# A change to a kernel

A Trainium2 kernel in raw Bass. Each change is traced through the code before it is run; then its result is given, and at the end why.

## The inputs

From the reference program:

~~~python
D_MODEL = 1024
BATCH = 1
SEQ = 512
DEPTH = 2
DEC_BATCH = 8
DEC_SEQ = 8
PAST_LEN = 2048
PAGE_SIZE = 128
HEAD_DIM = 64
N_MIXERS = 4
H_A = D_MODEL // (N_MIXERS * HEAD_DIM)
H_B = D_MODEL // (N_MIXERS * HEAD_DIM)
H_C = D_MODEL // (N_MIXERS * HEAD_DIM)
H_D = D_MODEL // (N_MIXERS * HEAD_DIM)
MIX_WIDTH = (H_A + H_B + H_C + H_D) * HEAD_DIM
DK_B = HEAD_DIM // 2
GLA_RANK = 16
GLA_TAU = 16.0
CHUNK = 64
Q_BLOCK = 128
ROPE_THETA = 500000.0
ROPE_DIMS = HEAD_DIM // 4
DILATIONS = ((128, 1), (512, 4), (2048, 16))
MAX_WINDOW = 2048
SB_BIAS_INIT = -6.0
D_FF = 2 * D_MODEL
EPS = 1e-6
PROJ_SIZES = (
    H_A * HEAD_DIM, H_A * HEAD_DIM, H_A * HEAD_DIM, H_A, H_A, H_A * HEAD_DIM,
    H_B * DK_B, H_B * DK_B, H_B * HEAD_DIM, H_B * HEAD_DIM, GLA_RANK,
    H_C * HEAD_DIM, H_C * HEAD_DIM, H_C * HEAD_DIM,
    H_D * HEAD_DIM, H_D * HEAD_DIM, H_D * HEAD_DIM,
)
N_IN = sum(PROJ_SIZES)
kernel_name = "hybrid_mlstm_gla_dilated_stickbreak_decoder_step"
~~~

The reference program's inputs, by name, type and shape:

~~~text
x_prompt: float32 [1, 512, 1024]
x_sample: float32 [8, 8, 1024]
cache_sb_k: float32 [2, 160, 128, 4, 64]
cache_sb_v: float32 [2, 160, 128, 4, 64]
page_table: int32 [8, 16]
cache_win_k: float32 [2, 8, 2048, 4, 64]
cache_win_v: float32 [2, 8, 2048, 4, 64]
state_mlstm_c: float32 [2, 8, 4, 64, 64]
state_mlstm_n: float32 [2, 8, 4, 64]
state_mlstm_m: float32 [2, 8, 4]
state_gla_s: float32 [2, 8, 4, 32, 64]
g_ffn1_pre: float32 [2, 1024]
w_ffn1_in: float32 [2, 1024, 4096]
w_ffn1_out: float32 [2, 2048, 1024]
g_ffn1_post: float32 [2, 1024]
g_mix_pre: float32 [2, 1024]
w_in: float32 [2, 1024, 3352]
b_ig: float32 [2, 4]
b_fg: float32 [2, 4]
g_head_a: float32 [2, 256]
w_gla_a2: float32 [2, 16, 128]
b_gla_a: float32 [2, 128]
g_head_b: float32 [2, 256]
b_sb: float32 [2, 4]
w_out: float32 [2, 1024, 1024]
g_mix_post: float32 [2, 1024]
g_ffn2_pre: float32 [2, 1024]
w_ffn2_in: float32 [2, 1024, 4096]
w_ffn2_out: float32 [2, 2048, 1024]
g_ffn2_post: float32 [2, 1024]
~~~

## The kernel

This version passes the check below. Parts that the changes do not touch are left out, as marked.

~~~python
from contextlib import ExitStack, contextmanager
import math
import numpy as np
import concourse.bass as bass
from concourse import mybir
ALU = mybir.AluOpType
ACT = mybir.ActivationFunctionType
AX = mybir.AxisListType
F32 = mybir.dt.float32
I32 = mybir.dt.int32
F32R = mybir.dt.float32r
D_MODEL = 1024
SEQ = 512
DEPTH = 2
DEC_BATCH = 8
DEC_SEQ = 8
# ... lines 17 to 20 left out
HD = 64
H = 4
DK_B = HD // 2
RANK = 16
TAU = 16.0
CHUNK = 64
D_FF = 2 * D_MODEL
EPS = 1e-6
ROPE_HALF = HD // 8
# ... lines 30 to 32 left out
P = 128
KC = D_MODEL // P
W4 = H * HD
NS = DEC_BATCH * DEC_SEQ
NT = SEQ + NS
PT_TILES = SEQ // P
TILES = PT_TILES + 1
ROWS = [P] * PT_TILES + [NS]
HALF = NT // 2
# ... lines 42 to 46 left out
NEAR = DILATIONS[1][0]
FAR_TILES = (PAST_LEN - NEAR) // (2 * P)
WIN_TILES = FAR_TILES + NEAR // P
UT = 4
SG = 4
# ... lines 52 to 54 left out
PARTS = ((slice(0, P), slice(0, PT_TILES)), (slice(0, NS), slice(PT_TILES, TILES)))
# ... lines 56 to 74 left out
    rs, rh, rq = p // (H * DEC_SEQ), p // DEC_SEQ % H, p % DEC_SEQ
# ... lines 76 to 116 left out
        S = dict(**{s: st.enter_context(nc.semaphore(f"{name}_{s}")) for s in sems.split()})
        st2 = ExitStack()
        def sb(n, shape, dt=F32):
            return st.enter_context(nc.sbuf_tensor(f"{name}_{n}", shape, dt))
# ... lines 121 to 132 left out
def stepper(eng, sem):
    n = [0]
    def step(ins):
        n[0] += 1
        ins.then_inc(sem, 1)
        eng.wait_ge(sem, n[0])
    return step
def layer_row(w, l):
    return w[bass.ds(l, 1), :].rearrange("o n -> (o n)").partition_broadcast(P)
# ... lines 142 to 145 left out
SLOT = 2048
Y_SUM, X_SUM = 6, 7
LAST_BANK = X_SUM
# ... lines 149 to 171 left out
    (_, src, width), = BLOCKS[0][1]
# ... lines 173 to 179 left out
    return dict(sq=sb("y_sq", [P, 2, HALF]), t=sb("t", [P, HALF]), tmp=sb("tmp", [P, 2, HALF]),
                xsq=sb("x_sq", [P, 4, HALF]))
# ... lines 182 to 202 left out
    f, half, _ = units[q]
# ... lines 204 to 218 left out
        dve.tensor_tensor(acc, acc, F["sq"][:, q % 2], ALU.add).then_inc(S["y_added"], 1)
# ... lines 220 to 222 left out
    f, half, _ = last_unit(kind)
    bank = E["ps"][:, LAST_BANK, 0:HALF]
# ... lines 225 to 229 left out
    dve.tensor_tensor(acc, acc, F["sq"][:, 0], ALU.add).then_inc(S["y_added"], 1)
# ... lines 231 to 251 left out
def fin_vector(dve, E, S, F, N, tiles, low=True, behind=None):
# ... lines 253 to 256 left out
        dve.tensor_tensor(F["tmp"][:, n % 2], E["Y"][:, f, hs], E["inv"][:, hs], ALU.mult).then_inc(S["tmp_done"], 1)
# ... lines 258 to 260 left out
        dve.tensor_tensor(E["X"][:, f, hs], E["X"][:, f, hs], F["tmp"][:, n % 2], ALU.add).then_inc(S["x_new"], 1)
# ... lines 262 to 347 left out
    _, visits = out_plan(nk)
# ... lines 349 to 371 left out
        cols = slice(f * P % width, f * P % width + P)
# ... lines 373 to 448 left out
AQ, BQ, BK, CQ, DQ, AK, CK, DK = 0, 2, 3, 4, 6, 8, 8, 12
# ... lines 450 to 456 left out
GATE_ROWS = LOWRANK + RANK
QK_SCALE = HD ** -0.5
# ... lines 459 to 469 left out
        gate = sb("gate", [P, 4, HALF])
# ... lines 471 to 606 left out
                dve.tensor_tensor(gate[:, j, :], E["ps"][:, pair_of(i, j), 0:HALF], inv_x[:, half_of(j // 2)],
                                  ALU.mult).then_inc(S["scaled"], 1)
            def gated(i, j):
                dve.wait_ge(S["silu_done"], 4 * i + j + 1)
                dve.tensor_tensor(gate[:, j, :], gate[:, j, :], E["ps"][:, pair_of(i, j) + 1, 0:HALF],
                                  ALU.mult).then_inc(S["a_done"], 1)
# ... lines 613 to 646 left out
def project(nc, E, M, l, w_in, kind, side, early):
# ... lines 648 to 650 left out
    GATE_COL = W4
    BANKS = 6
    with stage(nc, "pr", sems) as (S, sb, block):
# ... lines 654 to 660 left out
        for b, (kind_, parts) in enumerate(BLOCKS):
# ... lines 662 to 860 left out
        def _(dve):
            def evict(u):
# ... lines 863 to 866 left out
                for rs, out, src, scale in copies(u):
                    if kind_ == "rows":
                        ins = dve.tensor_scalar(out, src, column(m), None, ALU.mult)
                    else:
                        ins = dve.scalar_tensor_tensor(out, src, scale, inv_x[rs, half_of(half)], ALU.mult, ALU.mult)
# ... lines 872 to 897 left out
def place(nc, name, at, shape, dt=F32):
    return nc.alloc_sbuf_tensor_at(name, shape, dt, offset=at)
def carve(region, at, shape):
    n = 1
    for x in shape[1:]:
        n *= x
    v = region[0:shape[0], at:at + n]
    if len(shape) == 2:
        return v
    names = "abcdef"[:len(shape) - 1]
    sizes = dict(zip(names, shape[1:]))
    return v.rearrange(f"p ({' '.join(names)}) -> p {' '.join(names)}", **sizes)
SBUF_END = 229344
ROOM = SBUF_END - 4 * (2 * KC * NT + 3 * 2 * SLOT)
ROOM_W = ROOM + 4 * 2 * KC * NT
# ... lines 913 to 918 stand in the diff
def part(S, prefix):
    return {n[len(prefix) + 1:]: x for n, x in S.items() if n.startswith(prefix + "_")}
def paced(last, weights):
    total, plan, seen = sum(weights), [], 0
    for w in weights:
# ... lines 924 to 955 stand in the diff
                dve.tensor_tensor(v, tmp[rs, a, ts], tmp[rs, b, ts], op).then_inc(S["rotated"], 1)
        yield
        for t, r in enumerate(ROWS):
            dve.wait_ge(S["turned_k"], t + 1)
            src = E["ps"][:, K_BANK, 0:2 * r].rearrange("p (k t) -> p k t", k=2)
            dve.tensor_copy(M["CKT"][0:HD, 0:H:2, tok(t)], src[0:HD])
            dve.tensor_copy(M["CKT"][HD:P, 1:H:2, tok(t)], src[HD:P]).then_inc(S["k_out"], 1)
            yield
# ... lines 964 to 975 stand in the diff
        pe.wait_ge(M["mx"]["ml_n_copied"], 2)
        for t, r in enumerate(ROWS):
            for at, bank, out, turned in ((0, Q_BANK, "q_out", "turned_q"), (W4, K_BANK, "k_out", "turned_k")):
                if t >= 1:
                    pe.wait_ge(S[out], t)
                for pair in range(2):
                    mm = pe.transpose(E["ps"][:, bank, pair * r:(pair + 1) * r],
                                      M["CQK"][:r, t, at + pair * P:at + (pair + 1) * P], E["ident"][:r, :r])
# ... lines 984 to 1018 stand in the diff
        for pair in range(2):
            n = 2 * t + pair
            act.wait_ge(S["head_turned"], n + 1)
            act.activation(M["mixT"][:, chunk + pair, tok(t)], E["ps"][:, bank + n % 2, 0:r], ACT.Copy).then_inc(S["head_out"], 1)
    yield
def head_tensor(pe, E, S, h, bank):
# ... lines 1025 to 1027 left out
    for t, r in enumerate(ROWS):
        for pair in range(2):
            n = 2 * t + pair
            if n >= 2:
                pe.wait_ge(S["head_out"], n - 1)
            pe.transpose(E["ps"][:, bank + n % 2, 0:r], h[:r, t, pair * P:(pair + 1) * P],
# ... lines 1034 to 1043 stand in the diff
                       "n_turned n_copied")
def mlstm(nc, E, M, l, I, O, C, side):
    S = part(M["mx"], "ml")
    left = place(nc, "ml_left", LEFT, [P, LEFT_WORDS])
    room = left[:, 0:4 * NT]
    lines = place(nc, "ml_lines", ROOM, [P, 3072])
    small = iter(range(4 * NT, LEFT_WORDS))
    def sb(n, shape):
        at = [next(small) for _ in range(math.prod(shape[1:]))][0]
        return carve(left, at, shape)
    later = side["zw"][:].rearrange("p g n -> p (g n)")
    ig, fy, sp_, lf, lfc, floor, bsum, wrow, ws = (
        carve(room, k * NT, [H, NT]) if k < 4 else carve(lines, (k - 4) * NT, [H, NT]) for k in range(9))
    em, keep = carve(E["A"], 0, [H, NT]), M["keep"]
# ... lines 1058 to 1065 stand in the diff
    pair_last = place(nc, "ml_pair_last", SPARE + 4 * (512), [NS, DEC_BATCH // 2, P])
    m = place(nc, "ml_m", SPARE + 4 * (1024), [H, NT])
    arow = place(nc, "ml_arow", SPARE + 4 * (1024 + NT), [P, NT])
# ... lines 1069 to 1071 left out
    gain = carve(E["A"], 2 * NT + 512, [P, W4])
# ... lines 1073 to 1078 left out
    cols = sb("cols", [P, 3, TILES, H])
    ea_col = sb("ea_col", [NS, H])
    decay = sb("decay", [P, 4, H])
    den = sb("den", [P, TILES, H])
    den2 = sb("den2", [P, TILES, H])
    pn = sb("pn", [4 * H, P])
    np_ = sb("np", [H, HD])
    ps = E["ps"]
    AUX, QB, BC, SC, OUT, PS, SS, NB = 3, 2, 0, 1, (2, 3), 2, (0, 1), 0
# ... lines 1088 to 1090 left out
    U = len(units)
# ... lines 1092 to 1097 left out
    def sync_program(sp):
# ... lines 1099 to 1105 left out
        for q in range(4):
            sp.dma_start(n0[H * q:H * q + H, :].rearrange("p (j d) -> p j d", j=2), nv[q]).then_inc(S["state"], 16)
        cv = I["state_mlstm_c"][bass.ds(l, 1)].rearrange("o (q j) h d e -> j h (o d) q e", j=2)
# ... lines 1109 to 1115 stand in the diff
        sp.dma_start(O["p_mlstm_c"][bass.ds(l, 1)].rearrange("o b h d e -> d (o b h) e"), pc[:, :, 0:HD]).then_inc(M["ml_stored"], 16)
        n += 1
# ... lines 1118 to 1137 left out
        n += 5
        yield
# ... lines 1140 to 1146 stand in the diff
        yield
        dve.wait_ge(S["cleared"], 1)
        dve.wait_ge(S["bias"], 48)
# ... lines 1150 to 1176 left out
        for rs, ts in PARTS:
# ... lines 1178 to 1195 left out
        for rs, ts in PARTS:
            kv = M["KA"][rs, ts, :].rearrange("p t (h d) -> p t h d", h=H)
            step(dve.tensor_tensor(kv, kv, cols[rs, 1, ts, :].unsqueeze(3).to_broadcast(list(kv.shape)), ALU.mult))
        for h in range(H):
            dve.tensor_tensor(km[:, h], M["KA"][:NS, PT_TILES, h * HD:(h + 1) * HD].unsqueeze(1).to_broadcast(
# ... lines 1201 to 1206 stand in the diff
            r, w = ROWS[c], width(c)
            if u >= 2:
# ... lines 1209 to 1216 stand in the diff
        for h in range(H):
            dve.wait_ge(S["out_copied"], H)
            dve.tensor_tensor(c0[:, :, h, :], c0[:, :, h, :],
                              decay[:, :, h].unsqueeze(2).to_broadcast([P, 4, HD + 1]), ALU.mult).then_inc(S["s_state_added"], 1)
            dve.wait_ge(S["s_state_added"], 2 * h + 1)
            dve.wait_ge(S["s_state_done"], h + 1)
# ... lines 1223 to 1246 stand in the diff
        act.activation(sp_[:], fy[:], ACT.Abs).then_inc(S["act_to_dve"], 1)
        act.wait_ge(S["act_to_dve"], 1)
        act.activation(sp_[:], sp_[:], ACT.Exp, scale=-1.0).then_inc(S["act_to_dve"], 1)
# ... lines 1250 to 1262 left out
        for u, (h, c) in enumerate(units):
# ... lines 1264 to 1267 left out
            act.activation(ex[:r, u % 2, 0:w], ps[:r, BC, 0:w], ACT.Exp,
                           bias=cols[:r, 0, c, h:h + 1]).then_inc(S["weights_done"], 1)
# ... lines 1270 to 1276 left out
            yield
        yield
# ... lines 1279 to 1292 stand in the diff
        yield
        yield
        pe.wait_ge(S["exps_done"], 3)
# ... lines 1296 to 1325 left out
        def outputs(u):
            h, c = units[u]
            r, bank = ROWS[c], OUT[h % 2]
# ... lines 1329 to 1371 left out
        yield
        pe.wait_ge(S["p_state_copied"], 1)
# ... lines 1374 to 1384 stand in the diff
def gla(nc, E, M, l, I, O, C, side):
    NCH = SEQ // CHUNK
    S = part(M["mx"], "gl")
    spent = M["RB"][:]
    s_state = carve(spent, 0, [P, DEC_BATCH, W4])
# ... lines 1390 to 1396 stand in the diff
    e1 = left(0, [P, NT])
    keep, low = mid, rest[0:RANK]
    qh, att = carve(room, 0, [P, 2, H * P]), carve(room, 1024, [P, 2, H * P])
    qh, att = (x.rearrange("p s (h t) -> p s h t", h=H) for x in (qh, att))
    kdt, s_qi = carve(room, 2048, [P, TILES, P]), left(0, [P, DEC_BATCH, NS])
    state = place(nc, "gl_state", SPARE, [P, NCH + 1, W4])
# ... lines 1403 to 1406 left out
    head_cols = left(1344, [P, W4])
    req_tok = carve(spent, (DEC_BATCH + TILES) * W4, [P, DEC_BATCH, NS])
# ... lines 1409 to 1415 stand in the diff
    ps = E["ps"]
    PRE, ATT, KEYS, UPD, OUT = (2, 3), 0, 1, 2, 3
    S_UPD = (1, 2)
# ... lines 1419 to 1421 left out
    def sync_program(sp):
        sp.wait_ge(M["mx"]["ml_head_scaled"], len(PARTS))
# ... lines 1424 to 1440 stand in the diff
        sp.wait_ge(S["state_new"], NCH)
        for h in range(H):
# ... lines 1443 to 1449 left out
        for h in range(H):
            sp.dma_start(O["s_gla_s"][bass.ds(l, 1), :, h].rearrange("o r d e -> d (o r) e"),
                         s_state[h * DK_B:(h + 1) * DK_B, :, h * HD:(h + 1) * HD]).then_inc(M["gl_stored"], 16)
# ... lines 1453 to 1466 stand in the diff
                              ALU.add).then_inc(S["y_ready"], 1)
        dve.wait_ge(S["y_ready"], 2)
        yield
# ... lines 1470 to 1476 stand in the diff
                                (chunks(bsum)[1], chunks(mid)[1], chunks(rest)[1], DEC_SEQ)):
            shape = [P, v.shape[1], size]
            step(dve.tensor_tensor(mv, v, v[:, :, size // 2 - 1:size // 2].to_broadcast(shape), ALU.subtract))
            step(dve.tensor_tensor(rv, v[:, :, size - 1:size].to_broadcast(shape), v, ALU.subtract))
        step(dve.tensor_copy(whole[:, 0:NCH], bsum[:, CHUNK - 1:SEQ:CHUNK]))
# ... lines 1482 to 1487 stand in the diff
            dve.tensor_tensor(dst[:], M["TR"][:, x, :], e[:], ALU.mult).then_inc(S["factors_ready"], 1)
        dve.wait_ge(S["factors_ready"], 4)
        dve.wait_ge(S["exps_done"], 5)
        yield
        def spread_query(t):
# ... lines 1493 to 1495 left out
            dve.tensor_tensor(qh[:, t % 2, :, 0:r], qq[:, tok(t)].unsqueeze(1).to_broadcast([P, H, r]),
                              head[:].unsqueeze(2).to_broadcast([P, H, r]), ALU.mult).then_inc(S["query_ready"], 1)
        spread_query(0)
        spread_query(1)
# ... lines 1500 to 1505 stand in the diff
            dve.wait_ge(S["att_done"], t + 1)
            if t >= 2:
# ... lines 1508 to 1513 left out
            if t < PT_TILES:
                dve.wait_ge(S["update_done"], 2 * t + 2)
                for j in range(2):
                    c = 2 * t + j
                    step(dve.tensor_tensor(upd[:], ps[:, UPD, j * W4:(j + 1) * W4], head_cols[:], ALU.mult))
                    dve.scalar_tensor_tensor(state[:, c + 1, :], state[:, c, :], whole[:, c:c + 1], upd[:],
                                             ALU.mult, ALU.add).then_inc(S["state_new"], 1)
                    dve.wait_ge(S["state_new"], c + 1)
            else:
# ... lines 1523 to 1545 stand in the diff
        act.activation(sp_[:], y[:], ACT.Abs).then_inc(S["act_to_dve"], 1)
        act.wait_ge(S["act_to_dve"], 1)
        act.activation(sp_[:], sp_[:], ACT.Exp, scale=-1.0).then_inc(S["act_to_dve"], 1)
        act.wait_ge(S["act_to_dve"], 2)
        act.activation(sp_[:], sp_[:], ACT.Ln, bias=1.0).then_inc(S["act_to_dve"], 1)
# ... lines 1551 to 1580 stand in the diff
        yield
        pe.wait_ge(S["factors_ready"], 4)
        pe.wait_ge(M["mx"]["ro_q_out"], TILES)
# ... lines 1584 to 1631 left out
        for s in range(DEC_BATCH):
            if s >= 2:
                pe.wait_ge(S["s_state_new"], s - 1)
            pe.matmul(ps[:, S_UPD[s % 2], 0:W4], s_kd[:, s, :], M["BVG"][:NS, PT_TILES, 0:W4], start=True,
# ... lines 1636 to 1644 stand in the diff
PROMPT_UNITS = [(i, h, kind) for i in range(PT_TILES) for h in range(H) for kind in ("window", "stick")]
# ... lines 1646 to 1662 left out
    return dict(turn_at=turn_at, out_at=out_at, final_at=final_at, events=events, outs=outs, ticks=ticks,
                turned_units=sorted(range(len(PROMPT_UNITS)), key=lambda u: events["unit", u]),
                finals=sorted((k for k in events if k[0] == "final"), key=lambda k: events[k]))
PA_SEMS = ("consts scores_done z_ready negated row_ready abs_done exp_done ln_done f_done sum_done scanned a_ready "
           "masked turned turn_free out_done inverse rows_ready final_copied ones_ready stored out_weights")
def prompt_attention(nc, E, M, l, I, O, C, side):
    G = prompt_plan()
# ... lines 1670 to 1676 left out
    S = part(M["mx"], "pa")
    ps = E["ps"]
    region = place(nc, "pa_left", LEFT, [P, LEFT_WORDS])
    def left(at, shape):
        return carve(region, at, shape)
    win_mask = place(nc, "pa_win_mask", ROOM, [P, SEQ])
# ... lines 1683 to 1685 left out
    mx = left(513, [P, PT_TILES, H])
# ... lines 1687 to 1689 left out
    bias = left(896, [P, H])
# ... lines 1691 to 1713 left out
        for _ in PROMPT_STEPS:
# ... lines 1715 to 1823 left out
    def scalar_program(act):
        for t in range(G["ticks"]):
# ... lines 1826 to 1837 left out
            for i, kind in G["final_at"].get(t, ()):
                e, chunk = events["final", i, kind], 4 if kind == "window" else 6
# ... lines 1840 to 1861 left out
    return dict(sync=sync_program, tensor=tensor_program, scalar=scalar_program, vector=vector_program,
                load_ahead=load_ahead, release_pages=release_pages)
SLOTS = 4
# ... lines 1865 to 1871 stand in the diff
    passes, units, chunks = [], [], []
# ... lines 1873 to 1891 left out
        passes.append(dict(kind=kind, window=window, g=g, unit0=unit0, end=end, chunk0=first, chunks=len(groups),
                           row=nth["window"] if window else None))
# ... lines 1894 to 1942 left out
    return dict(passes=passes, units=units, chunks=chunks, turn_at=turn_at, value_at=value_at, ends=ends, ticks=ticks,
                events=events, scored=scored, valued=valued)
def sample_attention(nc, st, E, M, l, I, C):
    ps = E["ps"]
    DQT, DKT = M["TR"][:, DQ:DQ + 2, :], M["TR"][:, DK:DK + H, :]
    G = side_plan()
    passes, units, chunks = G["passes"], G["units"], G["chunks"]
    U, NP_ = len(units), len(G["passes"])
# ... lines 1951 to 1963 left out
    S = {s: st.enter_context(nc.semaphore(f"sa_{s}")) for s in sems.split()}
    def sb(n, shape, dt=F32):
        return st.enter_context(nc.sbuf_tensor(f"sa_{n}", shape, dt))
# ... lines 1967 to 1971 left out
    pT = place(nc, "sa_pT", ROOM + 4 * (2 * SLOTS * SG * W4), [P, 2, UT * P])
    kt = place(nc, "sa_kt", ROOM_W, [P, 2, 2, SG * P])
# ... lines 1974 to 1980 stand in the diff
    rows = place(nc, "sa_rows", ROOM_W + 38400, [P, W4])
    tiny = sb("tiny", [P, 8])
    one, b, bcol, mx, total = (carve(tiny, at, shape) for at, shape in (
# ... lines 1984 to 1996 left out
    def load_unit(sp, values, n):
        m, i, t = units[n]
        c = chunks[m]
        slot, sem = (vn[:, n % SLOTS], vsem[n % SLOTS]) if values else (keys_at(n), pagesem[n % SLOTS])
# ... lines 2001 to 2037 left out
    def sync_tick(sp, t):
        nc.disable_value_cache = True
        if t == 0:
            for n in range(SLOTS):
                load_unit(sp, True, n)
# ... lines 2043 to 2048 stand in the diff
                sp.wait_ge(S["out_units"], G["valued"]["unit", n])
# ... lines 2050 to 2317 left out
    spent = [("scores_done", max(G["scored"].values())), ("scanned", len(sticks))]
    for name, events, parity in (("turned_a", ev_a, 0), ("turned_b", ev_b, 1)):
        spent.append((name, max(events["p", c["m"]] for c in sticks if c["m"] % 2 == parity) + 1))
    return dict(S=S, zw=zw, spent=spent, ticks=G["ticks"], early_sync=early_sync, early_gpsimd=early_gpsimd,
# ... lines 2322 to 2329 stand in the diff
    seen, weights = dict.fromkeys(STEPS, 0), []
    for tag in ORDER:
# ... lines 2332 to 2334 left out
    plan = paced(side["ticks"], weights)
# ... lines 2336 to 2346 left out
    with nc.Block() as block:
        @block.sync
        def _(sp):
            weave(sp, "sync")
            parts["pa"]["load_ahead"](sp)
# ... lines 2352 to 2357 stand in the diff
        def _(pe):
            weave(pe, "tensor")
# ... lines 2360 to 2406 left out
def mixing(nc, E, l, I, O, C):
    with ExitStack() as ctx:
        def sb(n, shape, dt=F32):
            return ctx.enter_context(nc.sbuf_tensor(n, shape, dt))
        TR = ctx.enter_context(nc.sbuf_tensor("TR", [P, TR_TILES, NT], F32, side="right"))
        RB = ctx.enter_context(nc.sbuf_tensor("RB", [P, TILES * (5 * W4 + H * (HD + 1))], F32, side="right"))
        KV = TILES * H * (HD + 1)
        M = dict(
            TR=TR, gates=sb("gates", [GATE_ROWS, NT]), RB=RB,
            KA=carve(RB, 0, [P, TILES, W4]), AO=carve(RB, TILES * W4, [P, TILES, W4]),
            VA=carve(RB, 2 * TILES * W4, [P, TILES, H, HD + 1]),
            CV=carve(RB, 2 * TILES * W4 + KV, [P, TILES, W4]),
            DKV=carve(RB, 3 * TILES * W4 + KV, [P, TILES, 2 * W4]),
# ... lines 2420 to 2426 left out
            M["mx"] = {n: sem(n) for n in ("ml_bias", "ml_keep", "ro_consts")}
# ... lines 2428 to 2445 left out
                M["mx"].update({f"{tag}_{n}": sem(f"{tag}_{n}") for n in names.split() if f"{tag}_{n}" not in M["mx"]})
            mixers(nc, E, M, l, I, O, C, side)
            clear(nc, {**side["S"], **E["page_sems"], **M["mx"], "ml_stored": M["ml_stored"], "gl_stored": M["gl_stored"]})
# ... lines 2449 to 2542 left out
                    dve.tensor_copy(out, src).then_inc(S["dve_out"], 1)
# ... lines 2544 to 2604 left out
                    dve.tensor_copy(dst, src).then_inc(S["dve_out"], 1)
# ... lines 2606 to 2623 left out
def program(nc, I, O, C):
    with ExitStack() as ctx:
        def sb(n, shape, dt=F32):
            return ctx.enter_context(nc.sbuf_tensor(n, shape, dt))
        E = dict(
            x=sb("x", [P, TILES * D_MODEL]), room=ctx.enter_context(nc.sbuf_tensor("room", [P, 2 * KC * NT + 3 * 2 * SLOT], F32, side="right")),
            A=sb("A", [P, 4 * NT]), ident=sb("ident", [P, P]), mean=sb("mean", [P, P]), eps=sb("eps", [P, 1]),
# ... lines 2631 to 2633 left out
            ps=ctx.enter_context(nc.psum_tensor("ps", [P, 8, 512], F32)))
# ... lines 2635 to 2674 left out
    arrays, I, O, C = {}, {}, {}, {}
# ... lines 2676 to 2678 left out
        I[name] = nc.dram_tensor(f"in_{name}", a.shape, mybir.dt.from_np(a.dtype), kind="ExternalInput").ap()
# ... lines 2680 to 2682 left out
    for name, shape in OUTPUTS.items():
# ... lines 2684 to 2687 left out
~~~

## The check

Each version is built for the chip and then run in the instruction-level simulator with its race detector on. The run must end, and the outputs must be finite and agree with the reference within bounds. A version can fail by a data race, a semaphore race, a deadlock, NaN or inf, wrong values, a read of memory that it has not written, or a refusal by the build. The simulator fills memory that was never written with NaN and refuses most reads of bytes that still belong to an earlier tile. The race detector takes semaphore waits and drains, with what follows from them, as order. Queue order serves between TensorE's matmuls and transposes, except in the row-tile case below; on another engine it does not order a compute instruction's write after an earlier compute instruction's read, whatever the distance. It also counts as data races, when nothing orders them, two engines on one PSUM bank and 32-partition quadrant, reads included; two matmuls from different row tiles of one tiling mode into one bank and quadrant; and two Pool instructions in which different Q7 cores both read or both write the same 16 partitions, the cores being counted from each operand's start partition. A wait on an engine's compute instruction covers its earlier compute instructions. Most reads of SBUF or PSUM bytes last written under another tensor's name are refused, padding included.

## Change 1, to the kernel above

~~~diff
--- before.py
+++ after.py
@@ -913,6 +913,7 @@
 TR_AT = ROOM - 4 * TR_TILES * NT
 RB_AT = (TR_AT - 4 * TILES * (5 * W4 + H * (HD + 1))) // 32 * 32
 SPARE = ROOM_W + 4 * 9856
+MASK_AT = ROOM_W + 27136
 LEFT_WORDS = 2976
 LEFT = (RB_AT - 4 * LEFT_WORDS) // 32 * 32
 EARLY_SLOTS = 3
@@ -924,32 +925,30 @@
         seen += w
         plan.append(round(last * seen / total))
     return plan
-RO_SEMS = "consts dve_step turned_q turned_k q_out k_out dve_out rotated"
-RO_STEPS = [1] * (2 + TILES)
+RO_SEMS = "consts turned_q turned_k q_out k_out dve_out rotated"
+RO_STEPS = [0] * 3 + [1] * TILES
 def rotary(nc, E, M, l, O, C, side):
     S = part(M["mx"], "ro")
     cos, sin = M["cos"], M["sin"]
-    tmp = place(nc, "ro_tmp", ROOM + 4 * 1792, [P, 4, TILES, 2 * H, ROPE_HALF])
+    tmp = place(nc, "ro_tmp", MASK_AT, [P, 4, TILES, 2 * H, ROPE_HALF])
     Q_BANK, K_BANK = 0, 1
     def sync_program(sp):
         for _ in RO_STEPS:
             yield
     def vector_program(dve):
-        step = stepper(dve, S["dve_step"])
         dve.wait_ge(S["consts"], 32)
-        for rs, ts in PARTS:
-            for t in range(ts.start, ts.stop):
-                v = M["CQK"][rs, t, :].rearrange("p (h d) -> p h d", h=2 * H)
-                shape = [rs.stop, 2 * H, ROPE_HALF]
-                x1, x2 = v[:, :, 0:ROPE_HALF], v[:, :, ROPE_HALF:2 * ROPE_HALF]
-                for k, (x, f) in enumerate(((x1, cos), (x2, sin), (x1, sin), (x2, cos))):
-                    ins = dve.tensor_tensor(tmp[rs, k, t], x, f[rs, t, :].unsqueeze(1).to_broadcast(shape), ALU.mult)
-                    if k == 3:
-                        step(ins)
-                    else:
-                        ins.then_inc(S["dve_out"], 1)
-        yield
-        dve.wait_ge(S["dve_out"], 3 * TILES)
+        for t, r in enumerate(ROWS):
+            rs = slice(0, r)
+            if t == 2:
+                yield
+            v = M["CQK"][rs, t, :].rearrange("p (h d) -> p h d", h=2 * H)
+            shape = [r, 2 * H, ROPE_HALF]
+            x1, x2 = v[:, :, 0:ROPE_HALF], v[:, :, ROPE_HALF:2 * ROPE_HALF]
+            for k, (x, f) in enumerate(((x1, cos), (x2, sin), (x1, sin), (x2, cos))):
+                dve.tensor_tensor(tmp[rs, k, t], x, f[rs, t, :].unsqueeze(1).to_broadcast(shape),
+                                  ALU.mult).then_inc(S["dve_out"], 1)
+        yield
+        dve.wait_ge(S["dve_out"], 4 * TILES)
         for rs, ts in PARTS:
             for a, b, o, op in ((0, 1, 0, ALU.subtract), (2, 3, ROPE_HALF, ALU.add)):
                 v = M["CQK"][rs, ts, :].rearrange("p t (h d) -> p t h d", h=2 * H)[:, :, :, o:o + ROPE_HALF]
@@ -964,12 +963,14 @@
     def scalar_program(act):
         yield
         yield
+        yield
         for t, r in enumerate(ROWS):
             act.wait_ge(S["turned_q"], t + 1)
             act.activation(M["CQT"][:, :, tok(t)], E["ps"][:, Q_BANK, 0:2 * r].rearrange("p (k t) -> p k t", k=2),
                            ACT.Copy, scale=QK_SCALE).then_inc(S["q_out"], 1)
             yield
     def tensor_program(pe):
+        yield
         yield
         yield
         pe.wait_ge(S["rotated"], 4)
@@ -984,35 +985,21 @@
                 mm.then_inc(S[turned], 1)
             yield
     return dict(sync=sync_program, tensor=tensor_program, scalar=scalar_program, vector=vector_program)
-HEAD_SEMS = "squared ssq_done root_log root_done head_gated head_scaled head_turned head_out "
-def head_vector(dve, S, B, h, gate):
-    n = len(PARTS)
-    for rs, ts in PARTS:
-        dve.tensor_tensor(B["sq"][rs, ts], h[rs, ts], h[rs, ts], ALU.mult).then_inc(S["squared"], 1)
-    dve.wait_ge(S["squared"], n)
-    for rs, ts in PARTS:
-        dve.tensor_reduce(B["ssq"][rs, ts, :], B["sq"][rs, ts].rearrange("p t (h d) -> p t h d", h=H), AX.X,
-                          ALU.add).then_inc(S["ssq_done"], 1)
-    for rs, ts in PARTS:
-        dve.tensor_tensor(h[rs, ts], h[rs, ts], gate[rs, ts], ALU.mult).then_inc(S["head_gated"], 1)
+HEAD_SEMS = "squared ssq_done gate_gained head_gated root_log root_done head_scaled head_turned head_out "
+def head_vector(dve, S, views):
     yield
-    dve.wait_ge(S["head_gated"], n)
-    dve.wait_ge(S["root_done"], n)
-    for rs, ts in PARTS:
-        hv = h[rs, ts].rearrange("p t (h d) -> p t h d", h=H)
-        dve.tensor_tensor(hv, hv, B["ssq"][rs, ts, :].unsqueeze(3).to_broadcast(list(hv.shape)),
-                          ALU.mult).then_inc(S["head_scaled"], 1)
+    dve.wait_ge(S["root_done"], len(PARTS))
+    for out, x, root in views:
+        dve.tensor_tensor(out, x, root.unsqueeze(3).to_broadcast(list(x.shape)), ALU.mult).then_inc(S["head_scaled"], 1)
     yield
     yield
-def head_scalar(act, E, M, S, B, chunk, bank):
-    n = len(PARTS)
-    act.wait_ge(S["ssq_done"], n)
+def head_scalar(act, M, E, S, ssq, bias, chunk, bank):
     for rs, ts in PARTS:
-        act.activation(B["ssq"][rs, ts, :], B["ssq"][rs, ts, :], ACT.Ln, bias=E["eps"][rs, 0:1],
+        act.activation(ssq[rs, ts, :], ssq[rs, ts, :], ACT.Ln, bias=bias[rs, 0:1] if bias is not None else 0.0,
                        scale=1.0 / HD).then_inc(S["root_log"], 1)
-    act.wait_ge(S["root_log"], n)
+    act.wait_ge(S["root_log"], len(PARTS))
     for rs, ts in PARTS:
-        act.activation(B["ssq"][rs, ts, :], B["ssq"][rs, ts, :], ACT.Exp, scale=-0.5).then_inc(S["root_done"], 1)
+        act.activation(ssq[rs, ts, :], ssq[rs, ts, :], ACT.Exp, scale=-0.5).then_inc(S["root_done"], 1)
     yield
     yield
     for t, r in enumerate(ROWS):
@@ -1034,10 +1021,12 @@
                          E["ident"][:r, :r]).then_inc(S["head_turned"], 1)
     yield
 ML_STORES = 3 + 2 * H + 5
+GAIN_UNIT = 3
+TINY = 1e-36
 GL_STORES = 2 * H
 ML_UNITS = [(h, c) for h in range(H) for c in range(TILES)]
-ML_STEPS = [2, 2, 2, 2, 2, 2, 2] + [1] * (len(ML_UNITS) + 1) + [1] + [1] * H + [2, 1, 1, 1, 1]
-ML_SEMS = HEAD_SEMS + ("consts state bias keep gains dve_step cleared pe_step dve_to_act act_to_dve dve_to_pe "
+ML_STEPS = [2, 2, 2, 2, 2, 2, 2] + [1] * (len(ML_UNITS) + 1) + [1] + [1] * H + [2, 1, 1, 1]
+ML_SEMS = HEAD_SEMS + ("den_added gains_b consts state bias keep gains dve_step cleared pe_step dve_to_act act_to_dve dve_to_pe "
                        "exps_done cols_turned cols_copied n0_turned "
                        "query_bcast query_ready keys_ready bcast_done scores_done weights_done probs_done "
                        "out_whole out_copied p_state_done s_state_done s_state_added p_state_copied "
@@ -1058,8 +1047,9 @@
     ex, pr = carve(room, 0, [P, 2, SEQ]), carve(room, 1024, [P, 2, SEQ])
     km, qm = carve(lines, 0, [NS, H, DEC_BATCH, HD]), carve(lines, 2048, [P, H, 4, NS])
     qd = carve(E["A"], 2 * NT, [P, H, NS])
-    hA, sq = carve(room, 0, [P, TILES, W4]), carve(lines, 0, [P, TILES, W4])
-    HB = dict(sq=sq, ssq=sb("ssq", [P, TILES, H]))
+    hA = carve(room, 0, [P, TILES, W4])
+    ssq = sb("ssq", [P, TILES, H])
+    sq = carve(later, 2340, [P, TILES, HD])
     oc = carve(later, 0, [P, H, TILES * (HD + 1)]).rearrange("p h (t e) -> p h t e", t=TILES)
     c0 = carve(later, 1300, [P, 4, H, HD + 1])
     sel = place(nc, "ml_sel", SPARE, [P, H, P])
@@ -1109,7 +1099,10 @@
         for j in range(2):
             for h in range(H):
                 sp.dma_start(c0[j * HD:(j + 1) * HD, :, h, 0:HD], cv[j, h]).then_inc(S["state"], 16)
-        for _ in range(1, 6 + U + 1):
+        for k in range(1, 6 + U + 1):
+            if k == 6 + GAIN_UNIT + 3:
+                sp.wait_ge(S["gate_gained"], len(PARTS))
+                sp.dma_start(gain[:], layer_row(I["g_head_b"], l)).then_inc(S["gains_b"], 16)
             yield
         n = 0
         sp.wait_ge(S["p_state_copied"], 1)
@@ -1140,7 +1133,6 @@
         yield
         yield
         assert n == ML_STORES
-        yield
     def vector_program(dve):
         step = stepper(dve, S["dve_step"])
         dve.memset(arow[:], 0.0).then_inc(S["cleared"], 1)
@@ -1201,6 +1193,20 @@
                 [NS, DEC_BATCH, HD]), tok_req[:].unsqueeze(2).to_broadcast([NS, DEC_BATCH, HD]),
                 ALU.mult).then_inc(S["keys_ready"], 1)
         yield
+        def gained(gate, part, sem, which):
+            rs, ts = PARTS[part]
+            dve.wait_ge(sem, 16)
+            dve.tensor_tensor(gate[rs, ts, :], gate[rs, ts, :],
+                              gain[rs].unsqueeze(1).to_broadcast([rs.stop, ts.stop - ts.start, W4]),
+                              ALU.mult).then_inc(which["gate_gained"], 1)
+        def head_sums(h):
+            for n, (rs, ts) in enumerate(PARTS):
+                dve.wait_ge(S["squared"], h + 1)
+                dve.tensor_reduce(ssq[rs, ts, h], sq[rs, ts], AX.X, ALU.add).then_inc(S["ssq_done"], 1)
+            dve.wait_ge(S["gate_gained"], len(PARTS))
+            for rs, ts in PARTS:
+                hv = oc[rs, h, ts, 0:HD]
+                dve.tensor_tensor(hv, hv, M["AO"][rs, ts, h * HD:(h + 1) * HD], ALU.mult).then_inc(S["head_gated"], 1)
         for u, (h, c) in enumerate(units):
             dve.wait_ge(S["weights_done"], u + 1)
             dve.wait_ge(S["scores_done"], u + 1)
@@ -1209,8 +1215,15 @@
                 dve.wait_ge(S["pe_step"], u - 1)
             dve.tensor_tensor(pr[:r, u % 2, 0:w], ex[:r, u % 2, 0:w], ps[:r, SC, 0:w],
                               ALU.mult).then_inc(S["probs_done"], 1)
+            if u in (GAIN_UNIT, GAIN_UNIT + 1):
+                gained(M["AO"], u - GAIN_UNIT, S["gains"], S)
+            if u in (GAIN_UNIT + 8, GAIN_UNIT + 9):
+                gained(M["BVG"][:, :, W4:], u - GAIN_UNIT - 8, S["gains_b"], part(M["mx"], "gl"))
+            if h >= 1 and c == 2:
+                head_sums(h - 1)
             yield
         yield
+        head_sums(H - 1)
         dve.wait_ge(S["p_state_done"], 1)
         dve.tensor_copy(pc[:], ps[:HD, PS, 0:H * (HD + 1)].rearrange("p (h e) -> p h e", h=H)).then_inc(S["p_state_copied"], 1)
         yield
@@ -1223,24 +1236,18 @@
             dve.tensor_tensor(c0[:, :, h, :], c0[:, :, h, :],
                               ps[:, SS[h % 2], 0:4 * (HD + 1)].rearrange("p (q e) -> p q e", q=4), ALU.add).then_inc(S["s_state_added"], 1)
             yield
+        dve.wait_ge(S["ssq_done"], H * len(PARTS))
         for rs, ts in PARTS:
             dv = oc[rs, :, ts, HD].rearrange("p h t -> p t h")
-            step(dve.tensor_copy(den[rs, ts], dv))
-            step(dve.scalar_tensor_tensor(den2[rs, ts], den[rs, ts], -1.0, den[rs, ts], ALU.mult, ALU.max))
-            step(dve.tensor_tensor(den2[rs, ts], den2[rs, ts], cols[rs, 2, ts, :], ALU.max))
-            step(dve.reciprocal(den2[rs, ts], den2[rs, ts]))
-            for h in range(H):
-                nt = ts.stop - ts.start
-                step(dve.tensor_tensor(hA[rs, ts, h * HD:(h + 1) * HD], oc[rs, h, ts, 0:HD],
-                                       den2[rs, ts, h].unsqueeze(2).to_broadcast([rs.stop, nt, HD]), ALU.mult))
-        yield
-        dve.wait_ge(S["gains"], 16)
-        for rs, ts in PARTS:
-            nt = ts.stop - ts.start
-            step(dve.tensor_tensor(M["AO"][rs, ts, :], M["AO"][rs, ts, :],
-                                   gain[rs].unsqueeze(1).to_broadcast([rs.stop, nt, W4]), ALU.mult))
-        yield
-        yield from head_vector(dve, S, HB, hA, M["AO"])
+            step(dve.scalar_tensor_tensor(den[rs, ts], dv, -1.0, dv, ALU.mult, ALU.max))
+            step(dve.tensor_tensor(den[rs, ts], den[rs, ts], cols[rs, 2, ts, :], ALU.max))
+            step(dve.scalar_tensor_tensor(den2[rs, ts], den[rs, ts], HD * EPS, den[rs, ts], ALU.mult, ALU.mult))
+            dve.scalar_tensor_tensor(ssq[rs, ts, :], den2[rs, ts], TINY, ssq[rs, ts, :], ALU.max,
+                                     ALU.add).then_inc(S["den_added"], 1)
+        yield
+        dve.wait_ge(S["head_gated"], H * len(PARTS))
+        yield from head_vector(dve, S, [(hA[rs, ts].rearrange("p t (h d) -> p h t d", h=H), oc[rs, :, ts, 0:HD],
+                                         ssq[rs, ts, :].rearrange("p t h -> p h t")) for rs, ts in PARTS])
     def scalar_program(act):
         yield
         act.wait_ge(S["dve_to_act"], 1)
@@ -1279,14 +1286,19 @@
         act.wait_ge(S["n_turned"], 1)
         act.activation(np_[:], ps[:H, NB, 0:HD], ACT.Copy).then_inc(S["n_copied"], 1)
         act.activation(pn[:], ps[:4 * H, NB, P:2 * P], ACT.Copy).then_inc(S["n_copied"], 1)
-        yield
-        yield from head_scalar(act, E, M, S, HB, 0, 2)
+        act.wait_ge(S["den_added"], len(PARTS))
+        yield from head_scalar(act, M, E, S, ssq, None, 0, 2)
     def copy_out(act, h):
         act.wait_ge(S["out_whole"], h + 1)
         act.activation(oc[:, h, 0:PT_TILES, :],
                        ps[:, OUT[h % 2], 0:PT_TILES * (HD + 1)].rearrange("p (t e) -> p t e", t=PT_TILES), ACT.Copy)
         act.activation(oc[:NS, h, PT_TILES, :],
                        ps[:NS, OUT[h % 2], PT_TILES * (HD + 1):TILES * (HD + 1)], ACT.Copy).then_inc(S["out_copied"], 1)
+        act.wait_ge(S["out_copied"], h + 1)
+        if h >= 1:
+            act.wait_ge(S["ssq_done"], h * len(PARTS))
+        act.activation(sq[:, 0:PT_TILES], oc[:, h, 0:PT_TILES, 0:HD], ACT.Square)
+        act.activation(sq[:NS, PT_TILES], oc[:NS, h, PT_TILES, 0:HD], ACT.Square).then_inc(S["squared"], 1)
     def tensor_program(pe):
         yield
         yield
@@ -1374,11 +1386,10 @@
         pe.wait_ge(S["s_state_added"], 2 * H)
         pe.transpose(ps[:H, NB, 0:HD], pc[:, :, HD], E["ident"][:HD, :HD])
         pe.transpose(ps[:4 * H, NB, P:2 * P], c0[:, :, :, HD].rearrange("p q h -> p (q h)"), E["ident"][:]).then_inc(S["n_turned"], 1)
-        yield
         yield from head_tensor(pe, E, S, hA, 2)
     return dict(sync=sync_program, tensor=tensor_program, scalar=scalar_program, vector=vector_program)
-GLA_STEPS = [1, 2, 2, 2, 2, 1] + [2] * TILES + [1, 1, 1, 1] + [1, 1, 1, 1]
-GL_SEMS = HEAD_SEMS + ("consts params states cleared dve_step low_ready pre_done pre_out y_ready act_to_dve "
+GLA_STEPS = [1, 2, 2, 2, 1, 1, 1] + [2] * TILES + [1, 1, 1, 1] + [1, 1, 1]
+GL_SEMS = HEAD_SEMS + ("consts params states cleared s_cleared dve_step low_ready pre_done pre_out y_ready act_to_dve "
                        "sums_ready exps_done factors_ready query_ready att_done att_ready keys_turned keys_ready "
                        "update_done state_new out_done out_copied s_query_ready s_keys_ready s_update_done "
                        "s_state_new")
@@ -1390,7 +1401,7 @@
     region = place(nc, "gl_left", LEFT, [P, LEFT_WORDS])
     def left(at, shape):
         return carve(region, at, shape)
-    HB = dict(sq=carve(spent, DEC_BATCH * W4, [P, TILES, W4]), ssq=left(600, [P, TILES, H]))
+    sq, ssq = carve(spent, DEC_BATCH * W4, [P, TILES, W4]), left(600, [P, TILES, H])
     hB = M["CQK"][:, :, 0:W4]
     room = place(nc, "gl_room", ROOM, [P, 3072])
     y, sp_, bsum, mid, rest = (carve(room, k * NT, [P, NT]) for k in range(5))
@@ -1409,7 +1420,6 @@
     tok_req = M["tok_req"]
     w2 = left(1856, [RANK, P])
     bias = left(1984, [P, 1])
-    gain = left(1600, [P, W4])
     whole = left(900, [P, NCH + DEC_BATCH])
     upd = left(512, [P, W4])
     s_kd = left(1856, [NS, DEC_BATCH, P])
@@ -1424,17 +1434,16 @@
         sp.wait_ge(M["mx"]["ro_rotated"], 4)
         sp.dma_start(w2[:], I["w_gla_a2"][bass.ds(l, 1)].rearrange("o r n -> (o r) n")).then_inc(S["params"], 16)
         sp.dma_start(bias[:], layer_col(I["b_gla_a"], l)).then_inc(S["params"], 16)
-        sp.dma_start(gain[:], layer_row(I["g_head_b"], l)).then_inc(S["params"], 16)
         for dst, n in ((keep, "keep_b"), (mask, "gla_mask"), (s_mask, "s_gla_mask"), (head, "gla_head"),
                        (head_cols, "gla_cols"), (req_tok, "request_tokens")):
             sp.dma_start(dst[:], C[n]).then_inc(S["consts"], 16)
         yield
         yield
-        sp.wait_ge(S["cleared"], 2)
+        sp.wait_ge(S["s_cleared"], 1)
         for h in range(H):
             sp.dma_start(s_state[h * DK_B:(h + 1) * DK_B, :, h * HD:(h + 1) * HD],
                          I["state_gla_s"][bass.ds(l, 1), :, h].rearrange("o r d e -> d (o r) e")).then_inc(S["states"], 16)
-        for _ in range(1, 10):
+        for _ in range(1, 11):
             yield
         sp.wait_ge(S["att_done"], TILES)
         M["load_prompt_consts"](sp)
@@ -1453,14 +1462,18 @@
         yield
         yield
         yield
-        yield
+    def clear_states(pool):
+        ml = part(M["mx"], "ml")
+        pool.wait_ge(ml["head_gated"], H * len(PARTS))
+        pool.wait_ge(ml["keys_ready"], H)
+        pool.wait_ge(ml["p_state_done"], 1)
+        pool.memset(s_state[:], 0.0).then_inc(S["s_cleared"], 1)
     def vector_program(dve):
         step = stepper(dve, S["dve_step"])
         dve.tensor_copy(low[:], M["gates"][LOWRANK:LOWRANK + RANK, :]).then_inc(S["low_ready"], 1)
         dve.memset(state[:, 0, :], 0.0).then_inc(S["cleared"], 1)
-        dve.memset(s_state[:], 0.0).then_inc(S["cleared"], 1)
-        yield
-        dve.wait_ge(S["params"], 48)
+        yield
+        dve.wait_ge(S["params"], 32)
         dve.wait_ge(S["pre_done"], 1)
         for half in range(2):
             dve.tensor_scalar(y[:, half * HALF:(half + 1) * HALF], ps[:, PRE[half], 0:HALF], bias[:, 0:1], None,
@@ -1470,7 +1483,6 @@
         dve.wait_ge(S["consts"], 16 * 6)
         dve.wait_ge(S["act_to_dve"], 3)
         step(dve.scalar_tensor_tensor(y[:], y[:], 0.0, sp_[:], ALU.min, ALU.subtract))
-        step(dve.tensor_scalar(y[:], y[:], 1.0 / TAU, None, ALU.mult))
         step(dve.tensor_tensor_scan(bsum[:], keep[:], y[:], 0.0, ALU.mult, ALU.add))
         yield
         for v, mv, rv, size in ((chunks(bsum)[0], chunks(mid)[0], chunks(rest)[0], CHUNK),
@@ -1482,6 +1494,8 @@
         dve.tensor_copy(whole[:, NCH:], bsum[:, SEQ + DEC_SEQ - 1:NT:DEC_SEQ]).then_inc(S["sums_ready"], 1)
         yield
         for n, (dst, x, e) in enumerate(((qi, BQ, y), (qq, BQ, e1), (kk, BK, mid), (kd, BK, rest))):
+            if n == 2:
+                yield
             if n == 0:
                 dve.wait_ge(M["ml_stored"], 16 * ML_STORES)
             dve.wait_ge(S["exps_done"], n + 1)
@@ -1500,6 +1514,13 @@
         dve.tensor_tensor(s_qi[:], qi[:, SEQ:NT].unsqueeze(1).to_broadcast([P, DEC_BATCH, NS]), req_tok[:],
                           ALU.mult).then_inc(S["s_query_ready"], 1)
         yield
+        def head_sums(t):
+            r = ROWS[t]
+            dve.wait_ge(S["squared"], t + 1)
+            dve.tensor_reduce(ssq[:r, t, :], sq[:r, t].rearrange("p (h d) -> p h d", h=H), AX.X,
+                              ALU.add).then_inc(S["ssq_done"], 1)
+            dve.wait_ge(S["gate_gained"], len(PARTS))
+            dve.tensor_tensor(hB[:r, t, :], hB[:r, t, :], M["BVG"][:r, t, W4:], ALU.mult).then_inc(S["head_gated"], 1)
         for t, r in enumerate(ROWS):
             dve.wait_ge(S["keys_turned"], t + 1)
             dve.tensor_copy(kdt[:r, t, :], ps[:r, KEYS, 0:P]).then_inc(S["keys_ready"], 1)
@@ -1523,23 +1544,21 @@
                 dve.wait_ge(S["keys_ready"], TILES)
                 dve.tensor_tensor(s_kd[:], kdt[:NS, PT_TILES, :].unsqueeze(1).to_broadcast([NS, DEC_BATCH, P]),
                                   tok_req[:].unsqueeze(2).to_broadcast([NS, DEC_BATCH, P]), ALU.mult).then_inc(S["s_keys_ready"], 1)
+            if t >= 1:
+                head_sums(t - 1)
             yield
         dve.wait_ge(S["out_done"], TILES)
         for s in range(DEC_BATCH):
             dve.wait_ge(S["s_update_done"], s + 1)
-            step(dve.tensor_tensor(upd[:], ps[:, S_UPD[s % 2], 0:W4], head_cols[:], ALU.mult))
-            dve.scalar_tensor_tensor(s_state[:, s, :], s_state[:, s, :], whole[:, NCH + s:NCH + s + 1], upd[:],
-                                     ALU.mult, ALU.add).then_inc(S["s_state_new"], 1)
-            dve.wait_ge(S["s_state_new"], s + 1)
+            dve.scalar_tensor_tensor(s_state[:, s, :], s_state[:, s, :], whole[:, NCH + s:NCH + s + 1],
+                                     ps[:, S_UPD[s % 2], 0:W4], ALU.mult, ALU.add).then_inc(S["s_state_new"], 1)
+            if s == 1:
+                head_sums(TILES - 1)
             if s % 2 == 1:
                 yield
-        for rs, ts in PARTS:
-            nt = ts.stop - ts.start
-            step(dve.tensor_tensor(M["BVG"][rs, ts, W4:], M["BVG"][rs, ts, W4:],
-                                   gain[rs].unsqueeze(1).to_broadcast([rs.stop, nt, W4]), ALU.mult))
-        yield
-        dve.wait_ge(S["out_copied"], TILES)
-        yield from head_vector(dve, S, HB, hB, M["BVG"][:, :, W4:])
+        dve.wait_ge(S["head_gated"], TILES)
+        yield from head_vector(dve, S, [(v, v, ssq[rs, ts, :]) for rs, ts, v in (
+            (rs, ts, hB[rs, ts].rearrange("p t (h d) -> p t h d", h=H)) for rs, ts in PARTS)])
     def scalar_program(act):
         yield
         act.wait_ge(S["y_ready"], 2)
@@ -1551,30 +1570,35 @@
         yield
         yield
         act.wait_ge(S["sums_ready"], 1)
-        act.activation(y[:], bsum[:], ACT.Exp).then_inc(S["exps_done"], 1)
-        act.activation(e1[:], mid[:], ACT.Exp).then_inc(S["exps_done"], 1)
+        act.activation(y[:], bsum[:], ACT.Exp, scale=1.0 / TAU).then_inc(S["exps_done"], 1)
+        act.activation(e1[:], mid[:], ACT.Exp, scale=1.0 / TAU).then_inc(S["exps_done"], 1)
+        yield
         act.wait_ge(S["exps_done"], 2)
-        act.activation(mid[:], mid[:], ACT.Exp, scale=-1.0).then_inc(S["exps_done"], 1)
-        act.activation(rest[:], rest[:], ACT.Exp).then_inc(S["exps_done"], 1)
-        act.activation(whole[:], whole[:], ACT.Exp).then_inc(S["exps_done"], 1)
+        act.activation(mid[:], mid[:], ACT.Exp, scale=-1.0 / TAU).then_inc(S["exps_done"], 1)
+        act.activation(rest[:], rest[:], ACT.Exp, scale=1.0 / TAU).then_inc(S["exps_done"], 1)
+        act.activation(whole[:], whole[:], ACT.Exp, scale=1.0 / TAU).then_inc(S["exps_done"], 1)
         yield
         yield
         yield
         for t, r in enumerate(ROWS):
             act.wait_ge(S["out_done"], t + 1)
             act.activation(hB[:r, t, :], ps[:r, OUT, 0:W4], ACT.Copy).then_inc(S["out_copied"], 1)
+            act.wait_ge(S["out_copied"], t + 1)
+            act.activation(sq[:r, t], hB[:r, t, :], ACT.Square).then_inc(S["squared"], 1)
             yield
-        for _ in range(5):
+        for _ in range(4):
             yield
-        yield from head_scalar(act, E, M, S, HB, 2, 2)
+        act.wait_ge(S["ssq_done"], TILES)
+        yield from head_scalar(act, M, E, S, ssq, E["eps"], 2, 2)
     def tensor_program(pe):
         yield
-        pe.wait_ge(S["params"], 48)
+        pe.wait_ge(S["params"], 32)
         pe.wait_ge(S["low_ready"], 1)
         pe.wait_ge(M["mx"]["ml_head_out"], 2 * TILES)
         for half in range(2):
             mm = pe.matmul(ps[:, PRE[half], 0:HALF], w2[:], low[:, half * HALF:(half + 1) * HALF], start=True, stop=True)
         mm.then_inc(S["pre_done"], 1)
+        yield
         yield
         yield
         yield
@@ -1636,9 +1660,8 @@
                       stop=True).then_inc(S["s_update_done"], 1)
             if s % 2 == 1:
                 yield
-        yield
         yield from head_tensor(pe, E, S, hB, 2)
-    return dict(sync=sync_program, tensor=tensor_program, scalar=scalar_program, vector=vector_program)
+    return dict(clear_states=clear_states, sync=sync_program, tensor=tensor_program, scalar=scalar_program, vector=vector_program)
 PROMPT_SCORE, PROMPT_TURN, PROMPT_OUT = (0,), (1,), ((2,), (3,))
 PZ, PF = 5, 2
 PROMPT_STEPS = [i + 1 for i in range(PT_TILES) for _ in range(2 * H)] + [2] * 5
@@ -1865,7 +1888,7 @@
 SCORE_BANKS = (6,)
 OUT_BANK = 7
 TURN_A, TURN_B = (4,), (5,)
-MASK_TICK, QUERY_TICK = 6, 32
+MASK_TICK, QUERY_TICK = 24, 32
 Z_SLOTS = 2
 SIDE_ORDER = (("stick", 0), ("stick", 1), ("window", 0), ("window", 1))
 def side_plan():
@@ -1974,7 +1997,7 @@
     zs = place(nc, "sa_zs", ROOM_W + 8192, [P, Z_SLOTS, UT * P])
     f = place(nc, "sa_f", ROOM_W + 12288, [P, Z_SLOTS, UT * P])
     zw = place(nc, "sa_zw", ROOM_W + 16384, [P, GROUPS, ROW])
-    win_mask = place(nc, "sa_win_mask", ROOM_W + 27136, [P, WIN_TILES * P])
+    win_mask = place(nc, "sa_win_mask", MASK_AT, [P, WIN_TILES * P])
     qb = place(nc, "sa_qb", ROOM_W + 32256, [P, NP_, 2, SG, H, DEC_SEQ])
     new_mask = (place(nc, "sa_new_mask", ROOM_W + 36352, [P, GROUPS, NS]), sb("stick_mask", [P, GROUPS, NS]))
     head_cols = place(nc, "sa_head_cols", ROOM_W + 37376, [P, W4])
@@ -2043,6 +2066,7 @@
             for dst, src in ((new_mask[0][:], "s_win_new"), (head_cols[:], "head_cols"), (gather[:], "gather_rows")):
                 sp.dma_start(dst, C[src]).then_inc(S["late_consts"], 16)
         if t == MASK_TICK:
+            sp.wait_ge(M["mx"]["ro_rotated"], 4)
             sp.dma_start(win_mask[:], C["s_win_mask"]).then_inc(S["mask_loaded"], 16)
         for m, n in G["value_at"].get(t, ()):
             if n is not None and n + SLOTS < U:
@@ -2322,8 +2346,8 @@
                 keys=[landed(False, U - SLOTS + x) for x in range(SLOTS)], sync=sync_tick, gpsimd=gpsimd_tick, tensor=tensor_tick, scalar=scalar_tick, vector=vector_tick)
 TICK_RATE = dict(ml=0.565, ro=0.3, gl=0.43, pa=0.222)
 STEPS = dict(ml=ML_STEPS, ro=RO_STEPS, gl=GLA_STEPS, pa=PROMPT_STEPS)
-ORDER = (["ml"] * 35 + ["ro", "ml", "ro", "ml", "gl", "ml"] + ["ro", "ro", "gl"] * 2 + ["ro"] + ["gl"] * 13
-         + ["pa", "gl"] * 3 + ["pa"] * (len(PROMPT_STEPS) - 3))
+ORDER = (["ml"] * 13 + ["ro", "ml"] * 3 + ["ml"] * 18 + ["ml", "ro", "ml", "gl", "ml"] + ["ro", "ro", "gl"] * 2
+         + ["gl"] * 13 + ["pa", "gl"] * 3 + ["pa"] * (len(PROMPT_STEPS) - 3))
 def mixers(nc, E, M, l, I, O, C, side):
     parts = dict(pa=prompt_attention(nc, E, M, l, I, O, C, side), ml=mlstm(nc, E, M, l, I, O, C, side),
                  ro=rotary(nc, E, M, l, O, C, side), gl=gla(nc, E, M, l, I, O, C, side))
@@ -2352,6 +2376,8 @@
         @block.gpsimd
         def _(pool):
             for t in range(side["ticks"]):
+                if t == plan[ORDER.index("gl")]:
+                    parts["gl"]["clear_states"](pool)
                 side["gpsimd"](pool, t)
             parts["pa"]["release_pages"](pool)
         @block.tensor
~~~

### Trace

1. Hunks in order.
- `MASK_AT` is a new name for `ROOM_W + 27136`.
- Rotary: `ro_tmp` moves there, `dve_step` is dropped, the four products share `dve_out`, and there are eight steps.
- `head_vector` and `head_scalar` lose the square, sum and gate work, and take views and an `ssq`.
- mlstm: `sq` goes to `later` word 2340, `ssq` is kept, `gain` is loaded twice, `gained` and `head_sums` join the unit loop, and the denominators fold into `ssq`. ScalarE makes the squares in `copy_out`.
- gla: `gain` is dropped, Pool clears `s_state`, 1/TAU moves into the Exp scales, and `head_sums(t)` runs inside the tile loop. The sample update drops `upd` and `head_cols`.
- Side: `MASK_TICK` becomes 24 behind `ro_rotated`. `ORDER` changes, and Pool calls `clear_states`.

2. Step counts. `ML_STEPS` has 7+21+1+4+4 = 37 entries, and `ORDER` has 13+3+18+3 = 37 "ml". `RO_STEPS` has 8, and `ORDER` has 3+1+4 = 8. `GLA_STEPS` has 7+5+4+3 = 19, and `ORDER` has 1+2+13+3 = 19. The counts agree.

3. Rotary. Does `ro_tmp` fit its new place? 4·5·8·8 = 1280 words is 5120 bytes, so it ends at ROOM_W+32256, where `sa_qb` starts. `dve_out` rises 4 per tile, 20 in all, and `dve.wait_ge(S["dve_out"], 4 * TILES)` asks for 20 before the in-place write of `CQK`. The later mask DMA waits `ro_rotated` 4, all of them. Rotation ends in the third "ro" step, `ORDER` index 17. Summed rates put that near tick 14, so sync at tick 24 does not hold back the work it waits for. The PSUM turns still wait `ml_n_copied` 2.

4. mlstm buffers. `c0` ends at 1300+1040 = 2340 and `sq` takes 320 words, ending at 2660. `sa_zw` runs from byte 16384 to 27136, 2688 words if it fills that gap. ScalarE writes `sq` for head h after `ssq_done` reaches 2h, and VectorE reduces after `squared` reaches h+1. Head 0 writes without a wait, head 1 needs 2 and head 3 needs 6. `head_sums` adds two per head, so the next overwrite is ordered.

5. mlstm arithmetic. `den` becomes max(|d|, floor), `den2` is 64·EPS·den², and `ssq` gains max(den2, 1e-36). `Ln` with scale 1/64, then `Exp` with scale -0.5, gives (sum/64 + EPS·den²)^-0.5. Multiplying the unnormalised, gated `oc` by this equals the old division followed by the norm. The `ssq_done` wait of 8 precedes the fold, and `den_added` 2 precedes `Ln`. This holds.

6. Gains. Units 3 and 4 scale `AO` after `gains` 16. Sync then waits `gate_gained` 2 before reusing `gain`, and units 11 and 12 wait `gains_b` 16. The second DMA cannot overtake the reads. The gla `head_sums` waits on the two gla increments.

7. Pool clear. `s_state` covers RB words 0 to 2048: `KA` 0–1280 and part of `AO`. `head_gated` 8 covers the `AO` reads, `keys_ready` the VectorE reads of `KA`, and `p_state_done` TensorE's. Sync loads the state only after `s_cleared` 1. Any other wait on `cleared` lies in omitted lines, so it stays undecided.

8. gla sums. Which words does `ssq` hold? `left(600, [P, TILES, H])` gives region words 600 to 620, tile t at 600+4t. The context line `upd = left(512, [P, W4])` gives 512 to 768. Both carve the same `region`, so they overlap completely in `ssq`'s 20 words. In the old code `ssq` was written only in `head_vector`, after the last use of `upd`. The question is whether the new interleaving lets both be live at once.

9. The tile loop by hand.
- t=0: two passes of `step(dve.tensor_tensor(upd[:], ...))`, no `head_sums`.
- t=1: `upd` twice, then `head_sums(0)` writes words 600–603.
- t=2: `upd` twice again, over all of 512–767, destroying tile 0's sums. Then `head_sums(1)` writes 604–607.
- t=3: `upd` twice again, destroying tiles 0 and 1. Then `head_sums(2)` writes 608–611.
- t=4: the else branch does not touch `upd`, and `head_sums(3)` runs. In the sample loop `head_sums(4)` runs, and `upd` is no longer used there.
Tiles 2, 3 and 4 survive. Tiles 0 and 1 hold the columns of the last `upd`, state update c = 7.

10. Is this reported as a race instead? The reduce at t=1 sits before the `kdt` copy of t=2 on VectorE. That copy increments `keys_ready`, and `dve.wait_ge(S["update_done"], 2 * t + 2)` precedes the `upd` write. The update matmul needs tile 2's keys, so a TensorE wait on `keys_ready` would order the overwrite. That wait is in omitted lines, but the same matmul already depended on it. ScalarE reads after `act.wait_ge(S["ssq_done"], TILES)`, whose fifth reduce follows every `upd` write. The access looks ordered, and the contents are wrong.

11. Which values arrive? Words 600–607 are `upd` columns 88–95. They belong to head 1's columns (64–127), so `head_cols` leaves them nonzero on the head's key rows, 32 of the 128 partitions, and zero elsewhere. On those rows they are key-value sums of either sign. `head_scalar` computes `Ln(ssq / 64 + eps)`. A negative entry below about -6.4e-5 (with eps 1e-6) makes the argument negative, and `Ln` gives NaN. With 32 rows, 8 columns and signed projections, many entries are negative and larger than that. `Exp` keeps the NaN, and `head_scaled` multiplies it into `hB`. The zero rows get a factor near 1000, finite but wrong.

12. Remaining gla places. `sq` at RB 2048–3328 ends where `req_tok` begins. `squared` for tile t comes after `out_copied`, and `head_gated` follows `squared`, so ScalarE has finished reading `hB`. Moving 1/TAU past a linear scan and the subtractions into the Exp scales preserves the exponents, -1/TAU for the keys included. The unmasked sample update fills off-head blocks, while the store takes only the diagonal ones; these stay finite.

13. Weighing. The `upd`/`ssq` overlap occurs on every schedule, because VectorE issues in that order. It meets ScalarE's `Ln` first, where negative sums give NaN before any comparison of values. Wrong finite values would be the result only if no entry were sufficiently negative. An unseen wait on `cleared` for 2 would be a hang, but no printed line shows one. The forecast is NaN from the gla head norm.

Verdict before the run: it produces NaN or inf (chance of passing: 4 in 100).

### Result

The version produced NaN or inf.

~~~text
NonfiniteError: dt.float32@gl_left_4254_set+600:[[2976, 128], [1, 16]]_acted has 132 nan elements, 6.4453125%
~~~

## Trying a fix

Steps 8 to 11 found it. The message names `gl_left` at +600, 16 words by 128 partitions: `ssq` of the four prompt tiles, with 132 of its 2048 values NaN. A repair must part `upd` from `ssq`; moving `upd` to words 1600 to 1856, freed by `gain`, keeps `ssq` in place.

~~~diff
--- before.py
+++ after.py
@@ -1422,5 +1422,5 @@
     bias = left(1984, [P, 1])
     whole = left(900, [P, NCH + DEC_BATCH])
-    upd = left(512, [P, W4])
+    upd = left(1600, [P, W4])
     s_kd = left(1856, [NS, DEC_BATCH, P])
     ps = E["ps"]
~~~

`upd` then starts where `head_cols` ends and stops where `w2` and `s_kd` begin, so `ssq` keeps every tile's sums. The old `gain` held exactly these words from the early loads until after the sample loop, so a left-out gla view or prompt load there is unlikely. `ssq` stays where it was safe beside the prompt steps. The remaining risk is a second fault in the head norm or the overlapped stages that the NaN hid. Chance of passing: 85 in 100.

The patched version passed the check.

The run confirms that parting `upd` from `ssq` is enough for the check; the patched version was not run on a chip. The patch cures the fault: it adds no wait and gives up neither an overlap nor a part of the change. That no left-out view uses words 1600 to 1856 at that time was a guess from `gain`'s old lifetime, and the pass supports it without printing those lines.

## Why change 1 failed

The deciding rule comes from the code: two carves of one tensor that share words may not both hold live values. Before the change time protected them, since `ssq` was first written after the last use of `upd`; moving `head_sums` into the tile loop ended that. With the TensorE wait on `keys_ready` that step 10 infers, the order of the accesses is sound, so no race need be reported. A chip would overwrite the same bytes in the same order, so it would be harmed (not run).

The trace in hindsight. Steps 8, 9 and 11 decided it: the overlap, the trips by hand and the negative logarithm.

Step 8 is false in "`ssq` was written only in `head_vector`": the old `head_scalar` also wrote it, by `Ln` and `Exp`, likewise after the last `upd`.

Step 3's "near tick 14" rests on left-out weights and a left-out tick count; the printed rates, weighted by the step lists, sum to about 12.4 there. Step 7's wait on `cleared`, step 10's TensorE wait on `keys_ready` and step 11's contents of `head_cols` also rest on left-out lines.

The patched version differs from the failing one only in `upd`'s place, so the doubts about a hang on `cleared`, the late mask load and the other moves are settled for the check.

To carry over. When a change moves a buffer's first write earlier, into a loop that still uses scratch carved from the same region, compare the word ranges again: a layout that was safe by time may no longer be.
